# A change to a kernel

A Trainium2 kernel in raw Bass. Each change is traced through the code before it is run; then its result is given, and at the end why.

## The inputs

From the reference program:

~~~python
D_MODEL = 1024
BATCH = 1
SEQ = 1024
DEPTH = 2
N_A = DEPTH // 2
N_B = DEPTH - N_A
RET_HEADS = 4
RET_QK_DIM = D_MODEL // RET_HEADS
RET_V_DIM = 2 * D_MODEL // RET_HEADS
RET_CHUNK = 128
ROPE_BASE = 10000.0
RET_IN_WIDTH = 2 * RET_HEADS * RET_QK_DIM + 2 * RET_HEADS * RET_V_DIM
FOX_HEADS = 16
FOX_HEAD_DIM = D_MODEL // FOX_HEADS
Q_BLOCK = 128
FORGET_BIAS_CENTER = 2.0
D_FF = 4 * D_MODEL
EPS = 1e-6
MAX_POS_OFFSET = 4096
kernel_name = "yoco_retention_forgetting_attention_adaln"
_drawn_inputs = setup_inputs
def setup_inputs(seed: int = 0) -> dict:
    key = jax.random.key(seed)
    ks = jax.random.split(key, 24)
    f32 = jnp.float32
    D = D_MODEL
    def w(k, shape, fan_in, s=1.0):
        return jax.random.normal(k, shape, f32) * (s * fan_in ** -0.5)
    def gain(k, shape):
        return 1.0 + 0.02 * jax.random.normal(k, shape, f32)
    x = jax.random.normal(ks[0], (BATCH, SEQ, D), f32)
    c = jax.random.normal(ks[1], (BATCH, D), f32)
    offset = jax.random.randint(ks[2], (BATCH, 1), 0, MAX_POS_OFFSET, dtype=jnp.int32)
    positions = offset + jnp.arange(SEQ, dtype=jnp.int32)[None, :]
    return {
        "x": x,
        "c": c,
        "positions": positions,
        "norm_mix_gain": gain(ks[3], (DEPTH, D)),
        "norm_mlp_gain": gain(ks[4], (DEPTH, D)),
        "w_ada": w(ks[5], (DEPTH, D, 6 * D), D, 0.5),
        "b_ada": 0.02 * jax.random.normal(ks[6], (DEPTH, 6 * D), f32),
        "w_mlp_in": w(ks[7], (DEPTH, D, D_FF), D),
        "w_mlp_out": w(ks[8], (DEPTH, D_FF, D), D_FF),
        "ret_w_in": w(ks[9], (N_A, D, RET_IN_WIDTH), D),
        "ret_norm_gain": gain(ks[10], (N_A, RET_HEADS, RET_V_DIM)),
        "ret_w_out": w(ks[11], (N_A, RET_HEADS * RET_V_DIM, D), RET_HEADS * RET_V_DIM),
        "kv_norm_gain": gain(ks[12], (D,)),
        "kv_w_ada": w(ks[13], (D, 2 * D), D, 0.5),
        "kv_b_ada": 0.02 * jax.random.normal(ks[14], (2 * D,), f32),
        "kv_w": w(ks[15], (D, 2 * D + FOX_HEADS), D),
        "forget_bias": FORGET_BIAS_CENTER + 0.1 * jax.random.normal(ks[16], (FOX_HEADS,), f32),
        "k_norm_gain": gain(ks[17], (FOX_HEAD_DIM,)),
        "fox_w_in": w(ks[18], (N_B, D, 2 * D), D),
        "q_norm_gain": gain(ks[19], (N_B, FOX_HEAD_DIM)),
        "fox_w_out": w(ks[20], (N_B, D, D), D),
    }
def setup_inputs(seed=0):
    import zlib
    import numpy as np
    out = dict(_drawn_inputs(seed))
    spreads = {}
    factors = {'norm_mix_gain': 7.494,
     'norm_mlp_gain': 4.746,
     'ret_norm_gain': 8.0,
     'kv_norm_gain': 31.413,
     'kv_b_ada': 8.0,
     'forget_bias': 8.0,
     'k_norm_gain': 32.922,
     'q_norm_gain': 32.906}
    for name, (base, spread) in spreads.items():
        noise = np.random.default_rng([zlib.crc32(name.encode()), seed]).standard_normal(out[name].shape)
        drawn = base * np.exp(spread * noise) if base else spread * noise
        out[name] = __import__('jax').numpy.asarray(drawn.astype(out[name].dtype))
    for name, factor in factors.items():
        out[name] = (out[name] * factor).astype(out[name].dtype)
    return out
~~~

## The kernel

This version passes the check below. Parts that the changes do not touch are left out, as marked.

~~~python
from contextlib import ExitStack
import numpy as np
import concourse.bass as bass
from concourse import mybir
ALU = mybir.AluOpType
ACT = mybir.ActivationFunctionType
AX = mybir.AxisListType
F32 = mybir.dt.float32
F32R = mybir.dt.float32r
BF16 = mybir.dt.bfloat16
I32 = mybir.dt.int32
P = 128
D = 1024
S = 1024
KT = D // P
HALF = 512
# ... lines 17 to 24 left out
W_QK, W_V = 0, 8
W_RET = 16
W_MLP0 = 24
W_FK, W_FV = 28, 32
W_FQ, W_OG = 36, 40
W_FOX = 44
W_MLP1 = 48
A_QK, A_V, A_MLP0 = 8, 24, 56
A_FK, A_FF, A_FV, A_FQ, A_OG, A_MLP1, A_OUT = 60, 68, 69, 85, 93, 101, 105
# ... lines 34 to 36 left out
Z_RET, Z_MLP0, Z_FOX, Z_MLP1 = 0, 32, 36, 52
ZR_MLP1 = 36
# ... lines 39 to 44 stand in the diff
    def add(self, ins):
        ins.then_inc(self.sem, 1)
# ... lines 47 to 50 left out
    def loop(self, i, per, ahead=0):
# ... lines 52 to 57 left out
def build(nc, x, vec_a, vec_b, forget_bias, positions, w_ada, kv_w_ada, w_mlp_in, w_mlp_out, ret_w_in,
          ret_w_out, kv_w, fox_w_in, fox_w_out, ret_decay, out):
    with ExitStack() as ctx:
# ... lines 61 to 101 left out
        (misc,), (sq_high,), (q1_first, k1_first) = region(
            20 * 1024, [("misc", [P, 5, S], F32)], [("sq_high", [P, 2, S], F32R)], [("q1_first", [P, S], F32R), ("k1_first", [P, S], F32R)])
        (low_tiles,), (xb_hi, xb_lo) = region(
            8 * 1024, [("low_tiles", [P, 2, S], F32)], [("xb_hi", [P, S], F32R), ("xb_lo", [P, S], F32R)])
# ... lines 106 to 114 left out
        c_act = sb("c_act", [P, KT])
        lane_sum = sb("lane_sum", [P, P])
        ada_lanes = sb("ada_lanes", [P, 32])
# ... lines 118 to 127 left out
        rows_a, rows_b = low_tiles[0:112, 1, 0:P], low_tiles[0:67, 1, P:2 * P]
        wf_raw = low_tiles[:, 1, 2 * P:3 * P].rearrange("p (k n) -> p k n", n=FOX_HEADS)
        relu_out = low_tiles[:]
        t_stage = misc[:, 0:4, :].rearrange("p a (b n) -> p (a b) n", n=HALF)
        p_copy = low_tiles[:].rearrange("p a (b n) -> p (a b) n", n=HALF)
# ... lines 133 to 138 stand in the diff
        y_ret = misc[:, 0:2, :].rearrange("p a (b n) -> p (a b) n", n=HALF)
        y_sq = misc[:, 2, :].rearrange("p (b n) -> p b n", n=HALF)
        z_ret = misc[:, 3, :].rearrange("p (b n) -> p b n", n=HALF)
        rstd_ret = misc[:, 4, 0:HALF]
# ... lines 143 to 151 left out
        f_hi_row, f_lo_row, plus_row = (misc[0:FOX_HEADS, n, :] for n in (1, 0, 2))
        minus_row = low_tiles[0:FOX_HEADS, 1, :]
        MIX0_G, MLP_G, KV_G, RET_G, C_AT, KG, QG, FREQ = 0, 16, 32, 40, 56, 64, 65, 66
        ps = ctx.enter_context(nc.psum_tensor("ps", [P, 4, 2, HALF], F32))
# ... lines 156 to 161 stand in the diff
            return slice(hf * HALF, (hf + 1) * HALF)
        def h_item(b, pos):
# ... lines 164 to 194 left out
        ada_loaded = [sem(f"ada_loaded{i}") for i in range(2)]
# ... lines 196 to 204 left out
        ada_acc_done, ada_ps_done, ada_read = sem("ada_acc_done"), sem("ada_ps_done"), sem("ada_read")
        ada_turned = sem("ada_turned")
        angle_ready, c_trig_done = sem("angle_ready"), sem("c_trig_done")
        rot_done = sem("rot_done")
        hsq_ready, hsum_full = sem("hsq_ready"), sem("hsum_full")
        hsq_high_done, hsq_low_done = sem("hsq_high_done"), sem("hsq_low_done")
        hvar_ready, hrstd_done = sem("hvar_ready"), sem("hrstd_done")
# ... lines 212 to 223 left out
        f_log_hi, f_sum_lo, f_saved = sem("f_log_hi"), sem("f_sum_lo"), sem("f_saved")
        qk_hi_done, qk_lo_done = sem("qk_hi_done"), sem("qk_lo_done")
        qk_hi_saved = [sem(f"qk_hi_saved{i}") for i in range(2)]
# ... lines 227 to 231 left out
        s_full, s_read, max_split_done, max_loaded = (
# ... lines 233 to 255 left out
        HF0 = 4
# ... lines 257 to 298 left out
        V_ORDER, FV_ORDER = (0, 1, 2, 3, 4, 5, 6, 7), (2, 3, 4, 5, 6, 7, 0, 1)
# ... lines 300 to 304 left out
        FIRST_SRC = (1, 2, 4, 1, 2, 4)
# ... lines 306 to 323 left out
        for n, (b, i) in enumerate(P_OF):
# ... lines 325 to 327 left out
            for m in range(4):
                for at in ADDS[i]:
                    before = tile_adds.get((at, m), 0)
# ... lines 331 to 363 left out
        def split_part(t, first, count, n=HALF):
# ... lines 365 to 370 left out
        def in_batch(q, b, rows=sum_rows):
            raw = (lambda: raw_part(q, 0, 0, 8), lambda: rows(0, 2), lambda: rows(2, 2),
# ... lines 373 to 429 left out
        def _(sp):
# ... lines 431 to 433 left out
            def load_pair(p, slot, src, first=False):
                if not first:
                    sp.wait_ge(lo_done, p - 1)
                dst = w_raw[:, slot, :].rearrange("p (k m) -> p k m", k=src.shape[1])
                sp.dma_start(dst, src).then_inc(w_loaded[slot], 16)
            def in_pair(w, col):
                return in_w(w)[:, :, bass.ds(col, 256)]
            def out_pair(w, row, j):
                rows = w[bass.ds(row, 512), :].rearrange("(k p) n -> p k n", p=P)
# ... lines 443 to 455 stand in the diff
                        col = w * D + g * 256
                        sp.dma_start(slabs[g][:, w, 4 * x:4 * x + 4, :], in_w(w_ada[0])[:, 4 * x:4 * x + 4, col:col + 256])\
# ... lines 458 to 465 left out
            load_slab(2)
            sp.wait_ge(a_full, 7)
# ... lines 468 to 494 stand in the diff
                else:
                    sp.wait_ge(split_lo_done, in_split(0, q - 2, 3))
                dst = w_raw[:, q % 2, :].rearrange("p (k m) -> p k m", k=KT)
# ... lines 498 to 518 stand in the diff
                sp.dma_start(xT[quarter(n // 2, n % 2)], x_quarter(n // 2, n % 2)).then_inc(x_moved[n], 16)
            with sp.Fori(1, RET_HEADS) as h:
                for j in range(2):
                    load_pair(h * 2 + (W_RET + j), j, out_pair(ret_w_out, h * 512, j))
            def mlp_loads(base, layer, d_end):
# ... lines 524 to 528 left out
                def load_in(q):
# ... lines 530 to 534 left out
                    sp.dma_start(dst, in_pair(w_mlp_in[layer], 512 + 256 * q)).then_inc(in_loaded[q % 2], 16)
# ... lines 536 to 546 left out
                def load_a(b, n, parts=(0, 1)):
                    kh, mh, kp = SLABS[b], n // 2, n % 2
                    row, each = (0, 16)[b] * P, kh // 2
                    src = w_mlp_out[layer][row:row + 2 * kh * P, mh * HALF:mh * HALF + HALF]
                    src = src.rearrange("(k two p) n -> two p k n", two=2, p=P)[kp]
                    for x in parts:
                        dst = blk_a[n][:, x * each * HALF:(x + 1) * each * HALF].rearrange("p (k n) -> p k n", n=HALF)
                        sp.dma_start(dst, src[:, x * each:x * each + each, :]).then_inc(blk_a_loaded[n][x], 16)
# ... lines 555 to 583 left out
                load_pair(base + 2, 0, out_pair(w_mlp_out[layer], 28 * P, 0))
                load_pair(base + 3, 1, out_pair(w_mlp_out[layer], 28 * P, 1), first=True)
            mlp_loads(W_MLP0, 0, D_MLP0)
            sp.dma_start(wf_raw, in_w(kv_w)[:, :, 2 * D:2 * D + FOX_HEADS]).then_inc(small_loaded, 16)
# ... lines 588 to 599 stand in the diff
                    row = fox_tiles(h)[2][68 + n:69 + n, :].bitcast(F32)
                    sp.dma_start(row, max_rows[8 * n:8 * n + 8, :]).then_inc(max_loaded, 16)
            for g in range(2):
                for j in range(2):
                    load_pair(g * 2 + (W_FOX + j), j, out_pair(fox_w_out, g * 512, j))
                for h in range(9) if g == 0 else range(9, FOX_HEADS):
                    if h == 0:
                        sp.wait_ge(h_part_free, 1)
                        for dst, src in head_parts(1)[:4]:
                            sp.dma_start(dst, src).then_inc(second_qk_loaded, 16)
# ... lines 610 to 619 left out
        def _(pool):
# ... lines 621 to 626 left out
            for m in (ident, ident_b):
                if m is ident_b:
                    for t in range(3, 8):
                        pool.dma_start(xin[t], x[t * P:(t + 1) * P, :]).then_inc(stage_dma[t], 16)
                    pool.dma_start(misc[:, 4, :].bitcast(I32), positions.partition_broadcast(P)).then_inc(pos_loaded, 16)
# ... lines 632 to 649 left out
            def sum_squares(a):
                for hf in range(2):
                    squares_before, sums_before = 16 * a - 8 + 8 * hf, 13 * (a - 1) + 7 * hf
                    for k in range(1, 8 - hf):
# ... lines 654 to 656 left out
                        before = squared[:, 0, half(hf)] if k == 1 else rstd[:, half(hf)]
# ... lines 658 to 716 left out
            def mlp(layer):
                def load_b(e):
                    n = prod_of[e]
                    b, i = P_OF[n]
                    src, before, _ = src_of[e]
# ... lines 722 to 820 left out
            def prep(p, slot, first=False):
                act.wait_ge(w_loaded[slot], (p // 2) * 16 + 16 if isinstance(p, int) else p * 8 + (16 - 8 * slot))
                if not first:
                    act.wait_ge(w_begun, p)
                nc.scalar.activation(w_hi[:, slot, :], w_raw[:, slot, :], ACT.Copy).then_inc(hi_done, 1)
# ... lines 826 to 1291 left out
        def _(dve):
            step = Tally(dve_step)
            TT, TS, STT = nc.vector.tensor_tensor, nc.vector.tensor_scalar, nc.vector.scalar_tensor_tensor
            def chain(ins):
                step.add(ins)
                dve.wait_ge(dve_step, step.now())
            def prep(p, slot):
# ... lines 1299 to 1323 stand in the diff
                ins.then_inc(ada_read, 1)
            def modulation(b, scale_at, gain_at):
                STT(out=mod[:, b, :], in0=ada[:, scale_at:scale_at + KT], scalar=1.0,
                    in1=vec[:, gain_at:gain_at + KT], op0=ALU.add, op1=ALU.mult).then_inc(mod_done, 1)
                dve.wait_ge(mod_done, b + 4)
            def scaled(b, pos):
# ... lines 1330 to 1332 left out
                STT(out=h_temp(b, pos), in0=xT[:, k, half(hf)], scalar=mod[:, b, k:k + 1], in1=rstd[:, half(hf)],
                    op0=ALU.mult, op1=ALU.mult).then_inc(xn_ready, 1)
# ... lines 1335 to 1339 left out
            def normed(b, first, last):
                for pos in range(first, last):
                    scaled(b, pos)
                    if pos > first:
                        h_low(b, pos - 1)
                h_low(b, last - 1)
# ... lines 1346 to 1375 left out
            def part(g, x):
# ... lines 1377 to 1380 left out
                for k in range(4 * x, 4 * x + 4):
                    raw = slabs[g][:, :, k, :]
# ... lines 1383 to 1387 left out
                    ins = STT(out=ada_part, in0=raw, scalar=c_act[:, k:k + 1], in1=ada_part, op0=ALU.mult, op1=ALU.add)
# ... lines 1389 to 1392 left out
            def first_columns(g):
# ... lines 1394 to 1396 left out
                ins = TT(both(ada), mod_ps(g)[:, 0:4].rearrange("p (w k) -> p w k", k=2), both(bias_a), ALU.add)
# ... lines 1398 to 1441 left out
            chain(TS(turns, angle, 1 / TWO_PI, MAGIC, ALU.mult, ALU.add))
            chain(TS(posf, turns, MAGIC, None, ALU.subtract))
            for c in (c1, c2, c3):
                chain(STT(out=angle, in0=posf, scalar=-c, in1=angle, op0=ALU.mult, op1=ALU.add))
# ... lines 1446 to 1457 stand in the diff
                chain(TT(t2, x2, sinT[:], ALU.mult))
                step.add(TT(x1, x1, cosT[:], ALU.mult))
                chain(TT(x2, x2, cosT[:], ALU.mult))
                step.add(TT(x1, x1, t2, ALU.subtract))
                TT(x2, x2, t1, ALU.add).then_inc(rot_done, 1)
# ... lines 1463 to 1498 stand in the diff
                minus = (quarter(0, 0), quarter(0, 0), quarter(1, 0), quarter(1, 1))[i]
                at = quarter(*plus)
# ... lines 1501 to 1510 left out
            def gate_t_low(i):
                raw, hi, lo = gate_t_tiles(i)
                dve.wait_ge(split_hi_done, t_split(0, i))
                TT(lo, raw, hi.bitcast(F32), ALU.subtract).then_inc(split_lo_done, 1)
# ... lines 1515 to 1526 left out
            def gate_low(q, b):
                raw, hi, lo = in_batch(q, b, gate_sum_rows)
                dve.wait_ge(split_hi_done, in_split(0, q, b))
                TT(lo, raw, hi.bitcast(F32), ALU.subtract).then_inc(split_lo_done, 1)
            def gate_add(q, n):
# ... lines 1532 to 1535 left out
                    dve.wait_ge(stage_dma[T_SLOT + 1 - n], T_G + 16 * q)
# ... lines 1537 to 1558 stand in the diff
            gate_t_low(2)
# ... lines 1560 to 1590 stand in the diff
                STT(out=x_half, in0=bank[ring[q % 4]], scalar=ada[:, gate + q % 8:gate + q % 8 + 1],
                    in1=x_half, op0=ALU.mult, op1=ALU.add).then_inc(d_free, 1)
            def next_input(a, b, first, d_end, gate, ring, next_pair, scale_at, gain_at):
# ... lines 1594 to 1622 left out
                h_low(b, 6)
# ... lines 1624 to 1630 stand in the diff
                if first:
# ... lines 1632 to 1635 left out
                def scores(c):
                    dve.wait_ge(score_full, h * 4 + (c + 1))
                    TT(rs[:, c % 2, :], bank[4 + c % 2][:, 0:384], decay[:, 0:384], ALU.mult).then_inc(score_done, 1)
# ... lines 1639 to 1647 left out
                def state(c, d):
                    dve.wait_ge(kv_full, h * 6 + (2 * c + d + 1))
                    STT(out=ret_state[:, d, :], in0=ret_state[:, d, :], scalar=chunk_decay[:], in1=bank[6 + d],
                        op0=ALU.mult, op1=ALU.add).then_inc(state_done, 1)
                def z(hf, v):
# ... lines 1653 to 1658 left out
                    STT(out=z_ret[:, v % 2, :], in0=y_ret[:, v, :], scalar=gain_now[:, v:v + 1],
                        in1=rg[:, v, cols], op0=ALU.mult, op1=ALU.mult).then_inc(y_used, 1)
                    dve.wait_ge(y_used, h * 8 + (4 * hf + v + 1))
                    dve.wait_ge(yrstd_done, h * 2 + (hf + 1))
                    TT(z_ret[:, v % 2, :], z_ret[:, v % 2, :], rstd_ret, ALU.mult).then_inc(z_ready, 1)
# ... lines 1664 to 1669 left out
                def add_squares(hf, v):
# ... lines 1671 to 1673 left out
                    before = y_sq[:, 0, :] if v == 1 else y_acc
# ... lines 1675 to 1725 left out
            def mlp(layer, w_base, a_base, z_base, ready_base, gate):
                def square(s, j, out):
                    dve.wait_ge(a_free, s * 4 + (a_base + j + 1))
                    src = relu_out[:, j % 2, :]
                    if len(out.shape) == 3:
                        src = src.rearrange("p (b n) -> p b n", n=HALF)
# ... lines 1732 to 1743 left out
                def token_sums(i):
# ... lines 1745 to 1751 left out
                    for k in range(4) if i else ():
                        if i == 2:
                            t3 = xT[:, k, half(1)]
                            dve.wait_ge(in_sum_done, t_summed(layer + 1, 1))
                            ins = STT(out=t3, in0=xT[:, 4 + k, half(1)], scalar=shift_diff[:, k:k + 1], in1=t3,
# ... lines 1757 to 1924 left out
            def head_norms(trips, w_base, a_base, u_base, gain_at, tiles_free, between=None, begun=False):
# ... lines 1926 to 1929 left out
                def low(u, j):
                    dve.wait_ge(qk_hi_done, u + (j + 1))
                    TT(stage[:, j, :], stage[:, j, :], qk_hi[:, j % 2, :].bitcast(F32), ALU.subtract)\
                        .then_inc(qk_lo_done, 1)
# ... lines 1934 to 1960 left out
            def forget_weights_low():
                nc.vector.memset(wf[:].bitcast(F32), 0.0).then_inc(wf_zero_lo, 1)
                dve.wait_ge(wf_hi_done, 1)
# ... lines 1964 to 1975 stand in the diff
            STT(out=f_soft, in0=f_val, scalar=-1.0, in1=f_val, op0=ALU.mult, op1=ALU.max).then_inc(f_sum_lo, 1)
            nc.vector.memset(f_one, 1.0)
            dve.wait_ge(f_log_hi, 2)
            chain(STT(out=f_soft, in0=f_val, scalar=0.0, in1=f_soft, op0=ALU.min, op1=ALU.subtract))
            nc.vector.tensor_tensor_scan(f_val, f_one, f_soft, 0.0, ALU.mult, ALU.add).then_inc(f_sum_lo, 1)
# ... lines 1981 to 1988 left out
            def row_max(h, t):
# ... lines 1990 to 1992 left out
                if h == 0:
                    nc.vector.tensor_reduce(neg_max[:, i:i + 1], tile[:, 0:w], AX.X, ALU.max, negate=True)\
                        .then_inc(s_read, 1)
                else:
                    nc.vector.tensor_tensor_reduce(out=tile[:, 0:w], in0=tile[:, 0:w], in1=row_mask[:, S - w:S],
                                                   scale=-1.0, scalar=3e38, op0=ALU.add, op1=ALU.min,
                                                   accum_out=neg_max[:, i:i + 1]).then_inc(s_read, 1)
            def split_max(h):
                dve.wait_ge(s_read, h * 9 + 8)
# ... lines 2002 to 2004 left out
            def copy_max(h):
                dve.wait_ge(s_full, h * 9 + 9)
                nc.vector.tensor_copy(max_rows, score_pair(h, 8)[0:16, 0:P]).then_inc(s_read, 1)
            def y_gate(h, n):
# ... lines 2009 to 2014 left out
                TT(y_fox[mine, cols], bank[6 + n][mine, :], log_sum[sums, n, :], ALU.mult).then_inc(y_read, 1)
# ... lines 2016 to 2018 left out
                TT(y_fox[mine, cols], y_fox[mine, cols], fog[mine, cols], ALU.mult).then_inc(y_gated, 1)
            def z_low(pr, n):
                cols = slice(HALF * n, HALF * (n + 1))
                dve.wait_ge(z_hi_done, Z_FOX + pr * 2 + n + 1)
                TT(z_lo[:, pr % 4, cols], y_fox[:, cols], z_hi[:, pr % 4, cols].bitcast(F32), ALU.subtract)\
# ... lines 2024 to 2030 stand in the diff
            for t in (4, 5):
# ... lines 2032 to 2042 left out
            def next_max(h, tiles):
                if h + 1 < FOX_HEADS:
# ... lines 2045 to 2050 stand in the diff
                    next_max(h, (6, 7))
                else:
# ... lines 2053 to 2083 left out
        def _(pe):
            MM = nc.tensor.matmul
            mean_of_all = mean_all[:, 0:1].broadcast_to([P, P])
            def split_product(outs, hi, lo, b_hi, b_lo, k, last_k, begin, end, first_k=0):
                first, last = k == first_k, k == last_k
# ... lines 2089 to 2148 left out
            def ada_sums(chunk, ada_ps=ada_ps):
                pe.wait_ge(ada_turned, chunk)
                pe.wait_ge(ada_read, chunk)
                MM(ada_ps[:, 0:32], lane_sum[:], ada_lanes[:], start=True, stop=True,
                   skip_group_check=True).then_inc(ada_ps_done, 1)
# ... lines 2154 to 2230 left out
            def v_unit(i, w_base, a_base, order, between=None, upper_free=None):
                for slot in range(2):
                    pe.wait_ge(lo_done, i * 2 + (w_base + slot + 1))
                    for n, t in enumerate(order):
                        if slot == 0 and n in (0, 2):
                            pe.wait_ge(a_free, i * 8 + (a_base - (n == 0)))
                        if slot == 0 and t == 4 and upper_free:
                            pe.wait_ge(*upper_free)
                        tokens = slice(t * P, (t + 1) * P)
                        for k in range(4):
                            kt, cols = slot * 4 + k, slice(k * HALF, (k + 1) * HALF)
                            m = MM(bank[t], h_hi[:, kt, tokens], w_hi[:, slot, cols], start=kt == 0, stop=False)
                            if n == 0 and k == 0:
                                m.then_inc(w_begun, 1)
                            MM(bank[t], h_hi[:, kt, tokens], w_lo[:, slot, cols], start=False, stop=False)
                            m = MM(bank[t], h_lo[:, kt, tokens], w_hi[:, slot, cols], start=False, stop=kt == KT - 1)
                        if slot == 1:
                            m.then_inc(a_full, 1)
                        if slot == 1 and t == 5 and between:
                            pe.wait_ge(a_free, i * 8 + (a_base + 1))
                            between()
# ... lines 2252 to 2275 left out
            def in_body(i, w_base, a_base, after=None, b=None, between=None, half_way=None):
                if b is not None:
                    in_two_units(i * 2 + w_base, 0, i * 4 + a_base, a_base % 2, b, between or half_way)
                    for j in (2, 3):
                        in_unit(i * 2 + (w_base + 1), 1, j % 2, i * 4 + (a_base + j), (a_base + j) % 2)
                        if after and j == 2:
                            after(0)
                            after(1)
                    return
                for j in range(4):
                    in_unit(i * 2 + (w_base + j // 2), j // 2, j % 2, i * 4 + (a_base + j), (a_base + j) % 2)
                    if after and j:
                        after(j - 1)
                if after:
                    after(3)
# ... lines 2291 to 2318 left out
            for j in (2, 3):
                in_unit(W_QK + 1, 1, j % 2, A_QK + j, (A_QK + j) % 2)
            in_two_units(W_QK + 2, 0, A_QK + 4, A_QK % 2, 0)
# ... lines 2322 to 2338 stand in the diff
                def turn(c):
                    if c == 0 and first:
# ... lines 2341 to 2380 left out
                                   start=b == 0, stop=b == 1)
                        m.then_inc(kv_full, 1)
# ... lines 2383 to 2389 stand in the diff
                    for vt in range(VT):
                        for b, cols in ((0, slice(P, P + C)), (1, slice(0, P))):
# ... lines 2392 to 2408 left out
                    pe.wait_ge(ysq_added, h * 6 + (3 * hf + 3))
                    MM(bank[7 if hf else 4], mean_of_all, y_acc, start=True, stop=True).then_inc(yvar_full, 1)
# ... lines 2411 to 2417 stand in the diff
                turn(1)
                across(1)
# ... lines 2420 to 2443 left out
            def mlp(layer, w_base, a_base, d_base, z_base, b, between, after):
                def product(n):
                    i, at = P_OF[n][1], (n + 1) % 2 * 4
                    for e in pieces_of[n]:
# ... lines 2448 to 2450 left out
                        for k in range(2):
                            first = e == pieces_of[n][0] and k == 0
                            last = e == pieces_of[n][-1] and k == 1
# ... lines 2454 to 2488 left out
            def head_sums(u, j):
                pe.wait_ge(hsq_low_done, u + (j + 1))
                if j >= 2:
                    pe.wait_ge(hvar_ready, u + (j - 1))
# ... lines 2493 to 2495 left out
                m.then_inc(hsum_full, 1)
# ... lines 2497 to 2506 left out
            for k in range(KT):
                for hf in range(2):
                    for h in (h_hi, h_lo):
                        m = MM(bank[2 * (A_FF % 2) + hf], wf[:, k, :], h[:, k, half(hf)], start=k == 0 and h is h_hi,
# ... lines 2511 to 2518 stand in the diff
                job, i = h * 9 + t, 7 - t
                a1, b1, a2, b2 = fox_tiles(h)
                if t == 0 and h == 0:
                    pe.wait_ge(hvar_ready, 16)
# ... lines 2523 to 2530 left out
                if job >= 2:
                    pe.wait_ge(s_read, job - 1)
# ... lines 2533 to 2541 left out
            def max_transpose(h):
                pe.wait_ge(max_split_done, h * 2 + 2)
                pe.wait_ge(s_read, h * 9 + 7)
# ... lines 2545 to 2560 left out
            def values(h, n):
# ... lines 2562 to 2574 left out
                MM(bank[6 + hf][:, HALF - w:HALF], keys, probs[:, probs_slot(e), 0:w],
                   start=b == 0, stop=n in (HF0 - 1, NF - 1)).then_inc(pv_done, 1)
# ... lines 2577 to 2598 left out
            for i in range(2):
                for j in range(4 if i == 0 else 2):
# ... lines 2601 to 2606 stand in the diff
            for h in range(FOX_HEADS):
                logits(h, 0)
                logits(h, 1)
# ... lines 2610 to 2615 stand in the diff
                        if n == transpose_at(h):
                            max_transpose(h + 1)
                    values(h, n)
                if h % 8 == 7:
                    g = h // 8
                    pe.wait_ge(s_read, min(h + 2, FOX_HEADS) * 9)
# ... lines 2622 to 2643 left out
def kernel(x, c, positions, norm_mix_gain, norm_mlp_gain, w_ada, b_ada, w_mlp_in, w_mlp_out, ret_w_in,
# ... lines 2645 to 2651 left out
    ahead = np.arange(S)[None, :] - np.arange(P)[:, None]
# ... lines 2653 to 2676 left out
~~~

## The check

Each version is built for the chip and then run in the instruction-level simulator with its race detector on. The run must end, and the outputs must be finite and agree with the reference within bounds. A version can fail by a data race, a semaphore race, a deadlock, NaN or inf, wrong values, a read of memory that it has not written, or a refusal by the build. The simulator fills memory that was never written with NaN and refuses most reads of bytes that still belong to an earlier tile. The race detector takes semaphore waits and drains, with what follows from them, as order. Queue order serves between TensorE's matmuls and transposes, except in the row-tile case below; on another engine it does not order a compute instruction's write after an earlier compute instruction's read, whatever the distance. It also counts as data races, when nothing orders them, two engines on one PSUM bank and 32-partition quadrant, reads included; two matmuls from different row tiles of one tiling mode into one bank and quadrant; and two Pool instructions in which different Q7 cores both read or both write the same 16 partitions, the cores being counted from each operand's start partition. A wait on an engine's compute instruction covers its earlier compute instructions. Most reads of SBUF or PSUM bytes last written under another tensor's name are refused, padding included.

## Change 1, to the kernel above

~~~diff
--- before.py
+++ after.py
@@ -39,6 +39,7 @@
 E_QK, E_V, E_FK, E_FV, E_FQ, E_OG = 16, 80, 80, 112, 112, 144
 T_V, T_G, T_FK, T_FV, T_FQ = 16, 144, 272, 272, 336
 ADA0, ADA1, ADAKV = 0, 48, 96
+CHUNK_AT = {2: 2, 3: 3, 4: 4, 5: 5, 6: 6, 7: 7, 8: 12, 9: 13, 10: 8, 11: 9, 12: 10, 13: 11}
 class Tally:
     def __init__(self, sem):
         self.sem, self.n, self.run = sem, 0, 0
@@ -133,6 +134,7 @@
         c22_kept = misc[:, 4, 0:HALF]
         ada_raw = misc[:, 0:2, :]
         ada_acc = misc[:, 2, :]
+        ada_raw_fv, ada_acc_fv = misc[:, 3:5, :], low_tiles[:, 1, :]
         ada_part = low_tiles[:, 1, HALF:S].rearrange("p (a n) -> p a n", n=2 * P)
         slab_m, slab_s = (t[:, 0:4, :].rearrange("p (w a) (b n) -> p w (a b) n", w=2, n=2 * P) for t in (misc, stage))
         slabs = (slab_h[:], slab_m, slab_s, slab_t[:])
@@ -156,6 +158,7 @@
         pair = [ps[:, b, :, :].rearrange("p a n -> p (a n)") for b in range(4)]
         bank = [ps[:, b // 2, b % 2, :] for b in range(8)]
         ada_ps, ada_ps_v, ada_ps_g = bank[6], bank[0], bank[3]
+        ada_ps_fv, ada_ps_og, ada_ps_fox = bank[2], bank[4], bank[7]
         def stat_ps(a, hf):
             return bank[hf + (4 if a == 3 else 0)]
         def half(hf):
@@ -443,13 +446,18 @@
                 return rows[:, :, j * 512:(j + 1) * 512]
             def half_pair(w, j, col):
                 return w[j * 512:(j + 1) * 512, bass.ds(col, 512)].rearrange("(k p) n -> p k n", p=P)
-            def ada_load(chunk, k, w, col):
-                if isinstance(chunk, int) and chunk == 2 and k < 2:
+            def ada_load(at, k, raw=ada_raw):
+                chunk = CHUNK_AT[at]
+                if (at, k) < (2, 2):
                     sp.wait_ge(columns_full, 4)
                 else:
-                    sp.wait_ge(ada_acc_done, chunk * 8 + (k - 17))
-                sp.dma_start(ada_raw[:, k % 2, :], w[k * P:(k + 1) * P, bass.ds(col, 1024)])\
-                  .then_inc(ada_loaded[k % 2], 16)
+                    sp.wait_ge(ada_acc_done, at * 8 + (k - 17))
+                w = kv_w_ada if chunk >= 12 else w_ada[chunk // 6]
+                col = chunk % 6 * 1024
+                sp.dma_start(raw[:, k % 2, :], w[k * P:(k + 1) * P, col:col + 1024]).then_inc(ada_loaded[k % 2], 16)
+            def ada_loads(at, first, last, raw=ada_raw):
+                for k in range(first, last):
+                    ada_load(at, k, raw)
             def load_slab(g):
                 for x in range(2):
                     for w in range(2):
@@ -468,27 +476,32 @@
             sp.wait_ge(sq_ready, 7)
             load_pair(1, 1, in_pair(ret_w_in, 256), first=True)
             load_slab(3)
-            def body(p, srcs, chunk, w_a, col_a, ahead=False):
-                if ahead:
-                    for j in range(2):
-                        load_pair(p + (2 + j), j, srcs[j])
-                for j in range(2):
-                    if not ahead:
-                        load_pair(p + (2 + j), j, srcs[j])
-                    for k in range(4 * j, 4 * j + 4):
-                        ada_load(chunk, k, w_a, col_a)
-            body(W_QK, [in_pair(ret_w_in, 512 + 256 * j) for j in range(2)], 2, w_ada[0], 2048, True)
-            with sp.Fori(1, 3) as i:
-                body(i * 2 + W_QK, [in_pair(ret_w_in, i * 512 + 512 + 256 * j) for j in range(2)],
-                     i + 2, w_ada[0], i * 1024 + 2048)
+            def key_pair(p):
+                load_pair(p, p % 2, in_pair(ret_w_in, 256 * p))
+            def value_pair(p):
+                load_pair(p, p % 2, half_pair(ret_w_in, p % 2, 2048 + (p - W_V) // 2 * 512))
             def x_quarter(hf, kh):
                 return x_s[4 * kh:4 * kh + 4, :, half(hf)].rearrange("k p n -> p k n")
-            body(W_V - 2, [half_pair(ret_w_in, j, 2048) for j in range(2)], 5, w_ada[0], 5120)
+            key_pair(2)
+            key_pair(3)
+            ada_loads(2, 0, 4)
+            key_pair(4)
+            ada_loads(2, 4, 8)
+            key_pair(5)
+            key_pair(6)
+            ada_loads(3, 0, 4)
+            key_pair(7)
+            ada_loads(3, 4, 8)
+            value_pair(W_V)
+            ada_loads(4, 0, 4)
+            value_pair(W_V + 1)
+            ada_loads(4, 4, 8)
             for n in range(4):
                 sp.dma_start(x_quarter(n // 2, n % 2), xT[quarter(n // 2, n % 2)]).then_inc(x_moved[n], 16)
-            with sp.Fori(0, 3) as i:
-                body(i * 2 + W_V, [half_pair(ret_w_in, j, i * 512 + 2560) for j in range(2)],
-                     i + 6, w_ada[1], i * 1024)
+            for i in range(3):
+                for j in range(2):
+                    value_pair(W_V + 2 * i + 2 + j)
+                    ada_loads(5 + i, 4 * j, 4 * j + 4)
             def load_gate(q):
                 if q < 2:
                     sp.wait_ge(lo_done, W_V + 7 + q)
@@ -498,21 +511,14 @@
                 sp.dma_start(dst, in_pair(ret_w_in, 4096 + 256 * q)).then_inc(in_loaded[q % 2], 16)
             for j in range(2):
                 load_gate(j)
-                for k in range(4 * j, 4 * j + 4):
-                    ada_load(9, k, w_ada[1], 3072)
             for q in range(NG):
-                w_a, col_a = ((w_ada[1], 4096), (w_ada[1], 5120), (kv_w_ada, 0), (kv_w_ada, 1024))[q // 2]
-                k0 = 4 * (q % 2)
-                for k in range(k0, k0 + 2):
-                    ada_load(10 + q // 2, k, w_a, col_a)
+                ada_loads(8 + q // 4, q % 4 * 2, q % 4 * 2 + 2)
                 if q + 2 < NG:
                     load_gate(q + 2)
                 else:
                     j = q + 2 - NG
                     sp.wait_ge(split_lo_done, in_split(0, q, 3))
                     load_pair(W_RET + j, j, out_pair(ret_w_out, 0, j), first=True)
-                for k in range(k0 + 2, k0 + 4):
-                    ada_load(10 + q // 2, k, w_a, col_a)
             sp.wait_ge(c_added, added(0, NG - 1, 3))
             sp.wait_ge(ret_second_loaded, 48)
             for n in range(4):
@@ -588,12 +594,27 @@
             with sp.Fori(0, 2) as i:
                 for j in range(2):
                     load_pair(i * 2 + (W_FK + j), j, in_pair(kv_w, i * 512 + 256 * j))
-            with sp.Fori(0, 2) as i:
-                for j in range(2):
-                    load_pair(i * 2 + (W_FV + j), j, half_pair(kv_w, j, i * 512 + 1024))
-            with sp.Fori(0, 4) as i:
-                for j in range(2):
-                    load_pair(i * 2 + (W_FQ + j), j, in_pair(fox_w_in, i * 512 + 256 * j))
+            def fv_pair(n):
+                load_pair(W_FV + n, n % 2, half_pair(kv_w, n % 2, n // 2 * 512 + 1024))
+            def fox_pair(n):
+                load_pair(W_FQ + n, n % 2, in_pair(fox_w_in, n * 256))
+            fv_pair(0)
+            fv_pair(1)
+            for j in range(2):
+                sp.wait_ge(qk_hi_saved[j], 64)
+            ada_loads(10, 0, 4, ada_raw_fv)
+            fv_pair(2)
+            ada_loads(10, 4, 8, ada_raw_fv)
+            fv_pair(3)
+            ada_loads(11, 0, 4, ada_raw_fv)
+            fox_pair(0)
+            ada_loads(11, 4, 8, ada_raw_fv)
+            for n in range(1, 8):
+                fox_pair(n)
+            sp.wait_ge(hsum_full, 16)
+            sp.wait_ge(f_saved, 160)
+            ada_loads(12, 0, 8)
+            ada_loads(13, 0, 8)
             def save_max(h):
                 sp.wait_ge(s_read, h * 9 + 9)
                 for n in range(2):
@@ -1299,25 +1320,27 @@
                 dve.wait_ge(hi_done, p + 1)
                 TT(w_lo[:, slot, :], w_raw[:, slot, :], w_hi[:, slot, :].bitcast(F32), ALU.subtract)\
                     .then_inc(lo_done, 1)
-            def ada_tile(chunk, k):
-                dve.wait_ge(ada_loaded[k % 2], (chunk - 2) * 64 + (16 * (k // 2) + 16))
-                raw = ada_raw[:, k % 2, :]
+            def ada_tile(at, k, ring=ada_raw, acc=ada_acc):
+                dve.wait_ge(ada_loaded[k % 2], (at - 2) * 64 + (16 * (k // 2) + 16))
+                raw = ring[:, k % 2, :]
                 if k == 0:
-                    ins = TS(ada_acc, raw, c_act[:, 0:1], None, ALU.mult)
+                    ins = TS(acc, raw, c_act[:, 0:1], None, ALU.mult)
                 else:
-                    dve.wait_ge(ada_acc_done, chunk * 8 + (k - 16))
-                    ins = STT(out=ada_acc, in0=raw, scalar=c_act[:, k:k + 1], in1=ada_acc,
-                              op0=ALU.mult, op1=ALU.add)
+                    dve.wait_ge(ada_acc_done, at * 8 + (k - 16))
+                    ins = STT(out=acc, in0=raw, scalar=c_act[:, k:k + 1], in1=acc, op0=ALU.mult, op1=ALU.add)
                 ins.then_inc(ada_acc_done, 1)
                 if k == KT - 1:
-                    ada_turn(chunk)
-            def ada_turn(chunk):
-                dve.wait_ge(ada_acc_done, chunk * 8 - 8)
-                nc.vector.tensor_reduce(ada_lanes[:], ada_acc.rearrange("p (b n) -> p b n", n=32), AX.X, ALU.add,
+                    ada_turn(at, acc)
+            def ada_turn(at, acc):
+                dve.wait_ge(ada_acc_done, at * 8 - 8)
+                nc.vector.tensor_reduce(ada_lanes[:], acc.rearrange("p (b n) -> p b n", n=32), AX.X, ALU.add,
                                         apply_transpose=True).then_inc(ada_turned, 1)
-            def ada_lane_columns(chunk, src=ada_ps):
-                dve.wait_ge(ada_ps_done, chunk - 1)
-                cols = bass.ds(chunk * 8, 8)
+            def ada_tiles(at, first, last, ring=ada_raw, acc=ada_acc):
+                for k in range(first, last):
+                    ada_tile(at, k, ring, acc)
+            def ada_lane_columns(at, src=ada_ps):
+                dve.wait_ge(ada_ps_done, at - 1)
+                cols = slice(CHUNK_AT[at] * 8, CHUNK_AT[at] * 8 + 8)
                 for a in range(4):
                     rows = slice(32 * a, 32 * a + 32)
                     ins = TT(ada[rows, cols], src[rows, a:32:4], bias_a[rows, cols], ALU.add)
@@ -1446,12 +1469,11 @@
             TS(sinT[:], angle, PI, -PI, ALU.min, ALU.max).then_inc(angle_ready, 1)
             dve.wait_ge(angle_ready, 1)
             STT(out=cosT[:], in0=sinT[:], scalar=-1.0, in1=sinT[:], op0=ALU.mult, op1=ALU.max).then_inc(angle_ready, 1)
-            def ada_tiles(chunk, j):
-                for k in ((0, 1, 2), (3, 4, 5), (6, 7), ())[j]:
-                    ada_tile(chunk, k)
             dve.wait_ge(c_trig_done, 3)
             def rotary(unit, j):
                 dve.wait_ge(a_free, unit + (A_QK + j + 2))
+                if unit + j:
+                    dve.wait_ge(rot_done, (unit + j) // 2)
                 x1, x2 = stage[:, j, :], stage[:, j + 1, :]
                 t1, t2 = stage[:, T_SLOT, :], stage[:, T_SLOT + 1, :]
                 step.add(TT(t1, x1, sinT[:], ALU.mult))
@@ -1463,36 +1485,27 @@
             def first_trip():
                 prep(W_QK + 2, 0)
                 rotary(0, 0)
-                for k in range(3):
-                    ada_tile(2, k)
+                ada_tiles(2, 0, 3)
                 rotary(0, 2)
             def second_trip():
                 prep(W_QK + 3, 1)
-                for k in range(3, KT):
-                    ada_tile(2, k)
+                ada_tiles(2, 3, 8)
                 rotary(4, 0)
                 prep(W_QK + 4, 0)
-                for k in range(4):
-                    ada_tile(3, k)
+                rotary(4, 2)
                 ada_lane_columns(2)
-                for k in range(4, KT):
-                    ada_tile(3, k)
-                rotary(4, 2)
-            def qk_trip(i, before=None):
-                for j in range(4):
-                    if j % 2 == 0:
-                        prep(i * 2 + (W_QK + j // 2 + 1), (j // 2 + 1) % 2)
-                    if before and j == 1:
-                        before()
-                    ada_tiles(i + 2, j)
-                    if j == 3:
-                        ada_lane_columns(i + 2)
-                    if j % 2:
-                        rotary(i * 4, j - 1)
+            def later_trip(i):
+                prep(i * 2 + (W_QK + 1), 1)
+                ada_tiles(i + 1, 0, 6)
+                rotary(i * 4, 0)
+                prep(i * 2 + (W_QK + 2), 0)
+                ada_tiles(i + 1, 6, 8)
+                rotary(i * 4, 2)
+                ada_lane_columns(i + 1)
             first_trip()
             second_trip()
-            qk_trip(2, before=lambda: ada_lane_columns(3))
-            qk_trip(3)
+            later_trip(2)
+            later_trip(3)
             def gate_t_sums(i):
                 out = xT[(quarter(0, 0), quarter(1, 1), quarter(1, 0), quarter(0, 1))[i]]
                 plus = ((1, 0), (1, 1), (1, 1), (0, 1))[i]
@@ -1537,22 +1550,21 @@
                 TT(g_tiles[:, row, :], gate_banks(q)[at], g_kept[kept], ALU.add).then_inc(c_added, 1)
             def v_trip(i):
                 prep(i * 2 + (W_V + 1), 1)
-                for k in range(KT):
-                    ada_tile(i + 6, k)
                 if i < 3:
+                    ada_tiles(5 + i, 0, 8)
                     prep(i * 2 + (W_V + 2), 0)
             v_trip(0)
             for n in range(4):
                 dve.wait_ge(x_moved[n], 16)
             gate_t_sums(0)
-            ada_lane_columns(6, ada_ps_v)
+            ada_lane_columns(5, ada_ps_v)
             v_trip(1)
             gate_t_sums(2)
-            ada_lane_columns(7, ada_ps_v)
+            ada_lane_columns(6, ada_ps_v)
             v_trip(2)
             gate_t_sums(1)
             gate_t_sums(3)
-            ada_lane_columns(8, ada_ps_v)
+            ada_lane_columns(7, ada_ps_v)
             gate_t_low(0)
             v_trip(3)
             gate_sums(0)
@@ -1560,31 +1572,26 @@
             gate_t_low(1)
             gate_low(0, 0)
             gate_low(0, 1)
-            ada_lane_columns(9, ada_ps_v)
             gate_low(0, 2)
             gate_t_low(3)
             gate_low(0, 3)
             for q in range(NG):
-                chunk = 10 + q // 2
                 if q:
                     gate_low(q, 3)
                 if q + 1 < NG:
                     gate_sums(q + 1)
                     gate_low(q + 1, 0)
-                if q and q % 2 == 0:
-                    ada_lane_columns(chunk - 1, ada_ps_g)
-                for k in range(4 * (q % 2), 4 * (q % 2) + 2):
-                    ada_tile(chunk, k)
+                if q == 4:
+                    ada_lane_columns(8, ada_ps_g)
+                ada_tiles(8 + q // 4, q % 4 * 2, q % 4 * 2 + 2)
                 if q + 1 < NG:
                     gate_low(q + 1, 1)
                 for n in range(3):
                     gate_add(q, n)
                 if q + 1 < NG:
                     gate_low(q + 1, 2)
-                for k in range(4 * (q % 2) + 2, 4 * (q % 2) + 4):
-                    ada_tile(chunk, k)
             prep(W_RET, 0)
-            ada_lane_columns(13, ada_ps_g)
+            ada_lane_columns(9, ada_ps_g)
             def add_job(d_job, q, gate, ring):
                 dve.wait_ge(d_full, d_job + (q + 1))
                 x_half = xT[:, q % 8, half(q // 8)]
@@ -1624,7 +1631,7 @@
                 h_low(b, 7)
                 dve.wait_ge(rstd_done, 2 * a + 1 + FIRST_ROOTS)
                 normed(b, 8, 16)
-            dve.wait_ge(ada_read, 14)
+            dve.wait_ge(ada_read, 10)
             def ret_head(h, add, first=False):
                 chain(nc.vector.tensor_copy(gain_now[:], vec[:, bass.ds(h * VT + RET_G, VT)]))
                 decay, q_scale = (rdec_first, qdec_first) if first else (rdec, qdec)
@@ -1964,12 +1971,21 @@
                 dve.wait_ge(small_loaded, 64)
                 TT(wf[:, :, 32:32 + H16], wf_raw, wf[:, :, 0:H16].bitcast(F32), ALU.subtract).then_inc(wf_zero_lo, 1)
             head_norms(2, W_FK, A_FK, 0, KG, (stat_full, 5 + FIRST_ROOTS), forget_weights_low)
-            for n in range(1, 5):
-                prep(W_FV + n, n % 2)
+            fv_places = ada_raw_fv, ada_acc_fv
+            prep(W_FV + 1, 1)
+            ada_tiles(10, 0, 8, *fv_places)
+            prep(W_FV + 2, 0)
+            ada_tiles(11, 0, 4, *fv_places)
+            ada_lane_columns(10, ada_ps_fv)
+            ada_tiles(11, 4, 8, *fv_places)
+            prep(W_FV + 3, 1)
+            prep(W_FV + 4, 0)
             for j in range(4):
                 dve.wait_ge(stage_dma[j], E_FV)
             modulation(3, ADA1 + 8, MIX0_G + 8)
-            normed(3, 0, 16)
+            normed(3, 0, 8)
+            ada_lane_columns(11, ada_ps_fv)
+            normed(3, 8, 16)
             f_val, f_soft, f_one = (misc[0:H16, n, :] for n in (0, 1, 2))
             dve.wait_ge(a_free, A_FF + 1)
             chain(TT(f_val, f_val, misc[32:32 + H16, 0, :], ALU.add))
@@ -2024,7 +2040,11 @@
                     .then_inc(z_lo_done, 1)
             prep(W_OG + 1, 1)
             nc.vector.memset(fv_first[:, :, 64:128], 1.0).then_inc(ones_set, 1)
+            ada_tiles(12, 0, 8)
             prep(W_OG + 2, 0)
+            ada_tiles(13, 0, 4)
+            ada_lane_columns(12, ada_ps_og)
+            ada_tiles(13, 4, 8)
             for t in range(4):
                 row_max(0, t)
             prep(W_OG + 3, 1)
@@ -2045,6 +2065,8 @@
                     for t in tiles:
                         row_max(h + 1, t)
             for h in range(FOX_HEADS):
+                if h == 0:
+                    ada_lane_columns(13, ada_ps_fox)
                 if h % 8 == 0:
                     next_max(h, (0, 1, 2, 3, 4, 5))
                     y_gate(h, 0)
@@ -2322,17 +2344,16 @@
             in_unit(W_QK + 3, 1, 0, A_QK + 6, A_QK % 2)
             ada_sums(2)
             in_unit(W_QK + 3, 1, 1, A_QK + 7, (A_QK + 1) % 2)
-            in_body(2, W_QK, A_QK, b=0, half_way=lambda hf, k: ada_sums(3) if (hf, k) == (0, KT - 1) else None)
+            in_body(2, W_QK, A_QK, b=0)
+            ada_sums(3)
+            in_body(3, W_QK, A_QK, b=0)
             ada_sums(4)
-            in_body(3, W_QK, A_QK, b=0)
-            ada_sums(5)
-            with pe.Fori(0, 4) as i:
-                pe.wait_ge(ada_read, i + 6)
-                v_unit(i, W_V, A_V, V_ORDER, lambda: ada_sums(i + 6, ada_ps=ada_ps_v))
-            pe.wait_ge(ada_read, 10)
+            for i in range(4):
+                pe.wait_ge(ada_read, i + 5)
+                v_unit(i, W_V, A_V, V_ORDER, (lambda: ada_sums(i + 5, ada_ps=ada_ps_v)) if i < 3 else None)
             for q in range(NG):
                 in_products(0, q, ((A_V + 25, A_V + 26, A_V + 27), (A_MLP0, 0, 0)), gate_t_tiles, gate_banks,
-                            (lambda: ada_sums(9 + q // 2, ada_ps=ada_ps_g)) if q and q % 2 == 0 else None)
+                            (lambda: ada_sums(8, ada_ps=ada_ps_g)) if q == 4 else None)
             def ret_head(h, after=None, first=False):
                 def of(c):
                     return (rq_first, rk_first, rv_first) if first and c < 2 else (rq, rk, rv)
@@ -2383,7 +2404,7 @@
                 def inside(c):
                     pe.wait_ge(score_done, h * 4 + (c + 1))
                     if c == 0 and first:
-                        pe.wait_ge(ada_read, 14)
+                        pe.wait_ge(ada_read, 10)
                     if c == 2:
                         pe.wait_ge(y_copied, h * 8 + 4)
                     v, at = of(c)[2], C * (c % 2)
@@ -2411,7 +2432,7 @@
                 turn(0)
                 score(0)
                 if first:
-                    ada_sums(13, ada_ps=ada_ps_g)
+                    ada_sums(9, ada_ps=ada_ps_g)
                 state(0)
                 score(1)
                 inside(0)
@@ -2511,8 +2532,11 @@
                                stop=k == KT - 1 and h is h_lo)
             m.then_inc(a_full, 1)
             sums_of_last_two(4)
-            with pe.Fori(0, 2) as i:
-                v_unit(i, W_FV, A_FV, FV_ORDER, upper_free=(hvar_ready, 8))
+            for i in range(2):
+                if i:
+                    pe.wait_ge(ada_read, 11)
+                v_unit(i, W_FV, A_FV, FV_ORDER, lambda: ada_sums(10 + i, ada_ps=ada_ps_fv), upper_free=(hvar_ready, 8))
+            pe.wait_ge(ada_read, 12)
             in_body(0, W_FQ, A_FQ, lambda j: head_sums(8, j), 3)
             in_body(1, W_FQ, A_FQ, lambda j: head_sums(12, j), 3, after_trip(8))
             def score_tile(h, t):
@@ -2601,6 +2625,11 @@
                     in_unit(i * 2 + (W_OG + j // 2), j // 2, j % 2, i * 4 + (A_OG + j), (A_OG + j) % 2)
                     if (i, j) == (0, 0):
                         sums_of_last_two(12)
+                    if (i, j) == (0, 2):
+                        pe.wait_ge(hvar_ready, 16)
+                        ada_sums(12, ada_ps=ada_ps_og)
+                    if (i, j) == (0, 3):
+                        pe.wait_ge(ada_read, 13)
                     for t in {(0, 3): (0, 1), (1, 0): (2, 3), (1, 1): (4, 5)}.get((i, j), ()):
                         score_tile(0, t)
             last_og_units()
@@ -2610,6 +2639,11 @@
                 for n in range(NF):
                     if n + 2 < NF:
                         logits(h, n + 2)
+                    if (h, n) == (0, 0):
+                        pe.wait_ge(s_read, 9)
+                        ada_sums(13, ada_ps=ada_ps_fox)
+                    if (h, n) == (0, HF0):
+                        pe.wait_ge(ada_read, 14)
                     if h + 1 < FOX_HEADS:
                         for t in tiles_at(h, n):
                             score_tile(h + 1, t)
~~~

### Trace

1. The diff in order.
- `CHUNK_AT`: position `at` 2..13 maps to an `ada` column chunk; 12 and 13 go to positions 8 and 9, and 8..11 go to 10..13.
- New names: `ada_raw_fv` = `misc[:, 3:5, :]`, `ada_acc_fv` = `low_tiles[:, 1, :]`, and banks 2, 4, 7 as `ada_ps_fv/og/fox`.
- SP: `ada_load`/`ada_loads`; weight pairs interleaved by hand for QK, V, gates, FV and FQ; new waits on `qk_hi_saved`, `hsum_full` and `f_saved`.
- DVE: `ada_tile`, `ada_turn` and `ada_lane_columns` take position, ring and accumulator; the trips are rebuilt; `rotary` gains a `rot_done` wait; `ada_read` 14 becomes 10; positions 10, 11 move to FV and 12, 13 to OG and the first fox head.
- PE: `ada_sums` calls moved, with new `ada_read` waits 11, 12, 13, 14.

2. Counts. Tile (at, k) raises `ada_acc_done` to (at-2)*8+k+1. Load (at, k) waits for at*8+k-17, the tile two steps back: (2,2) waits 1, (6,3) waits 34, (13,7) waits 94. Tile (6,3) makes 36 and tile (6,1) makes 34, so the slot is free. `ada_loaded[k%2]` gains 64 per position; (11,0) needs 9*64+16 = 592. These agree.

3. Does the QK order hang? SP issues pairs 2, 3, then (2,0..3); (2,3) needs count 2, and `first_trip` does tiles 0..2. Pair 4 needs `lo_done` 3, from prep 2. Then (2,4..7), with prep 3 before tiles 3..7 on DVE. Pair 5 needs 4, pair 6 needs 5, which is prep 4 in `second_trip`. In the middle trip, pair 7 needs 6 (prep 5, ahead of tiles (3,0..5)), and pair 8 needs 7 (prep 6, ahead of tiles (3,6..7)); load (3,7) needs count 14, tile (3,5), met before prep 6. Pair 9 needs prep 7, ahead of tiles (4,0..5). No cycle.

4. V and gates. Pair 10 needs prep 8, pair 11 needs prep 9, and `v_trip(0)` issues prep 9 before `ada_tiles(5, 0, 8)`. Units 0..2 sum positions 5..7 with `ada_read` waits 5, 6, 7; unit 3 waits 8 and sums nothing. Gates take two tiles per q: q 0..3 is position 8, q 4..7 is position 9. `ada_sums(8)` comes at q == 4, `ada_sums(9)` in the first head. The `ada_read` wait of 10 follows `ada_lane_columns(9)`. Consistent.

5. Columns: positions 10, 11 give chunks 8, 9 (`ADA1` 48 + 16..31), including the `ADA1 + 8` that `modulation(3, ...)` needs: chunk 7, position 7, cols 56..63, ready long before. KV chunks 12, 13 are now positions 8, 9, before the fox part. Right addresses.

6. Rotary temporaries: is `t1`, read by the last `TT(x2, x2, t1, ...)`, overwritten too early by the next rotary? The new `dve.wait_ge(rot_done, (unit + j) // 2)` takes unit+j = 2, 4, 6 to 1, 2, 3, so the earlier rotary is finished.

7. The accumulator itself. `ada_turn` reads `acc` in a `tensor_reduce`; the next position's k == 0 writes `acc` with a TS. That tile waits only on `ada_loaded[0]`; the `ada_acc_done` wait belongs to k > 0. What separates reduce and TS, place by place?
- 2 to 3: `rotary(4, 0)` contains `chain` waits on later DVE work, and a wait covers earlier instructions.
- 3 to 4: `rotary` again, then `ada_lane_columns(3)`, whose `ada_ps_done` follows PE's `ada_turned` wait.
- 4 to 5, 5 to 6, 6 to 7, 7 to 8, 8 to 9: the matching `ada_lane_columns` stands before the next k == 0 each time. These close.

8. 10 to 11. DVE issues `prep(W_FV + 1, 1)`, `ada_tiles(10, 0, 8, *fv_places)` ending in the reduce over `low_tiles[:, 1, :]`, `prep(W_FV + 2, 0)`, then `ada_tiles(11, 0, 4, ...)`, whose first instruction writes `low_tiles[:, 1, :]`. `ada_lane_columns(10, ada_ps_fv)` comes only afterwards. Does any wait between cover the reduce?
- `ada_loaded[0]` at 592: load (11,0) waited for `ada_acc_done` 88-17 = 71, tile (10,6). Not the reduce.
- SP's preceding `fv_pair(3)`, p = 35, waited for `lo_done` 34, which is prep 33, ahead of the tiles on DVE.
- `prep(34)` waits for `hi_done` 35. ACT's `prep` waits for `w_loaded` and `w_begun` 34, the first matmul of slot 1 in `v_unit(0)`. PE reaches `ada_sums(10)`, the only printed waiter on `ada_turned` there, at slot 1, t == 5, after that increment.
- ACT's neighbouring lines are left out, but DVE increments nothing between the reduce's own `ada_turned` and this `prep`, so only a wait on `ada_turned` could carry the order, and the printed one is PE's.
The prep's TT stands between, but its completion is not awaited before the TS. Queue order on DVE does not order a write after an earlier read for the detector. The reduce's read and the TS's write of the same 1024 columns are unordered.

9. 12 to 13 has the same shape: `ada_tiles(12, 0, 8)`, `prep(W_OG + 2, 0)`, `ada_tiles(13, 0, 4)`. Load (13,0) waits for 87, tile (12,6). `hi_done` 43 rests on `w_begun` 42, the start of `in_unit` (0,2), while `ada_sums(12)` follows that unit. Again unordered, on `misc[:, 2, :]`.

10. Remaining places. Lanes: `ada_turn(11)` overwrites `ada_lanes` after `ada_lane_columns(10)`, so PE has read them. PE waits `ada_read` 11 before `v_unit(1)`; DVE gets there with loads (11,0..3) only, so no hang. Bank 2 is the first of FV_ORDER, finished by t == 5 of slot 1, and PE waits for `a_free` before `between()`; `ada_read` 11 and 12 guard its reuse. Bank 7 for position 13 has `s_read` 9 before and `ada_read` 14 before `values` from HF0 on. `misc` rows 0..2 reused by position 12 wait for `f_saved` 160.

11. The counts, addresses and bank handovers trace through. Two accumulator reuses, at 10 to 11 and 12 to 13, lack the wait that all earlier handovers have. The first is met on every schedule, since no chain of waits reaches the reduce. The forecast is a data race on `low_tiles[:, 1, :]` between `tensor_reduce` of position 10 and the TS of position 11.

Verdict before the run: it fails with a data race (chance of passing: 10 in 100).

### Result

The version failed with a data race.

~~~text
RaceCondition: Single-core race (core 0)
WRITE(misc) without proper synchronization with prior op READ(misc) which is DVE instruction #1185, but this WRITE is only synchronized with DVE instructions through #1184. The current op is SDMA packets on HWDGE queue of SP (qSPDynamicHW) engines 0,1,2,3,4,5,6,7,8,9,10,11,12,13,14,15 (#177 on engine 0).
Prior Instruction I-7734 : DVE TensorTensor wait:S[qk_hi_done]>=8 out=[dt.float32@stage_set+3072:[[6144, 128], [1, 1024]]] in=[dt.float32@stage_set+3072:[[6144, 128], [1, 1024]], dt.float32@misc_set+4096:[[5120, 128], [1, 1024]]] op=AluOpType.subtract  update:S[qk_lo_done]++1
Current Instruction I-407 :  SP DMACopy wait:S[ada_acc_done]>=64 out=[dt.float32@misc_set+4096:[[5120, 128], [1, 1024]]] in=[dt.float32@w_ada_set+7079936:[[6144, 128], [1, 1024]]] queue=qSPDynamicHW mode=Copy oob_is_err=True cce_op=AluOpType.bypass single_packet=False ant_dge_precooked=True  update:S[ada_loaded1]+=16
~~~

## Trying a fix

The blocked write is load (10, 1): 80 + 1 - 17 gives its `ada_acc_done` wait of 64, and element 4096 is `misc` row 4, the second slot of `ada_raw_fv`. The prior read is `low` in `head_norms` at u + j + 1 = 8, which takes `qk_hi[:, 1, :]` there. The new loop waits for `qk_hi_saved`, which likely covers the saving DMAs but not DVE's subtraction. `ada_loads(10, 0, 4, ada_raw_fv)` set this off; it needs `qk_lo_done` at 8, two trips of four, on SP before both slots. An unawaited DVE read also precedes a write at the handovers of steps 8 and 9: the reduces of positions 10 and 12 read the accumulator that the next TS overwrites. `ada_turned` at 10 and 12, the counts `ada_sums` uses, closes these before each TS.

~~~diff
--- before.py
+++ after.py
@@ -603,4 +603,5 @@
             for j in range(2):
                 sp.wait_ge(qk_hi_saved[j], 64)
+            sp.wait_ge(qk_lo_done, 8)
             ada_loads(10, 0, 4, ada_raw_fv)
             fv_pair(2)
@@ -1976,4 +1977,5 @@
             ada_tiles(10, 0, 8, *fv_places)
             prep(W_FV + 2, 0)
+            dve.wait_ge(ada_turned, 10)
             ada_tiles(11, 0, 4, *fv_places)
             ada_lane_columns(10, ada_ps_fv)
@@ -2043,4 +2045,5 @@
             ada_tiles(12, 0, 8)
             prep(W_OG + 2, 0)
+            dve.wait_ge(ada_turned, 12)
             ada_tiles(13, 0, 4)
             ada_lane_columns(12, ada_ps_og)
~~~

The eighth `low` stands in `head_norms`, ahead of every tile of position 10 on DVE, so the SP wait can be met and covers both ring slots. The two `ada_turned` waits follow their reduces on the same engine and cannot block on later work. The first fault may have hidden others: left-out users of `low_tiles` row 1, of `misc` rows 0 to 2, or of banks 2, 4 and 7. These keep the odds moderate. Chance of passing: 66 in 100.

The patched version failed with a data race.

~~~text
RaceCondition: Single-core race (core 0)
WRITE(q1_first) without proper synchronization with prior op WRITE(misc) that updates ada_loaded0 to 656, but this WRITE only waited on ada_loaded0 >= 640. Both are SDMA packets (numbered per (queue, engine) ring, over the whole run, in the order their producers registered them): prior is packets on HWDGE queue of SP (qSPDynamicHW) engines 0,1,2,3,4,5,6,7,8,9,10,11,12,13,14,15 (#202 on engine 0); current is packets on SWDGE queue 0 (qPoolDynamic) engines 0,1,2,3,4,5,6,7,8,9,10,11,12,13,14,15 (#214 on engine 0): different DMA queues, and nothing but a waited semaphore orders packets across queu [cut]
[cut]
~~~

### A second try, on top of the first

The first fault is gone: its cause held, and a second fault that it hid now shows. `ada_loaded0` at 656 is 10 * 64 + 16, load (12, 0) into `misc` row 0. The other write is a Pool DMA into `q1_first`, which with `k1_first` lies in that region, likely rows 0 and 1, as head 0's tiles; its issuing line is left out. Waiting for `hsum_full` and `f_saved` shows the old contents are finished, not that the rows are unclaimed, and `score_tile(0, ...)` starts in OG while position 13 still uses the ring. A semaphore alone cannot make both contents fit, so positions 12 and 13 need other rows or an earlier time. They fit in FV before `modulation(3, ...)`, in `ada_raw_fv`, `ada_acc_fv` and bank 2. The message is cut after the queues.

~~~diff
--- before.py
+++ after.py
@@ -159,5 +159,5 @@
         bank = [ps[:, b // 2, b % 2, :] for b in range(8)]
         ada_ps, ada_ps_v, ada_ps_g = bank[6], bank[0], bank[3]
-        ada_ps_fv, ada_ps_og, ada_ps_fox = bank[2], bank[4], bank[7]
+        ada_ps_fv = bank[2]
         def stat_ps(a, hf):
             return bank[hf + (4 if a == 3 else 0)]
@@ -611,10 +611,8 @@
             fox_pair(0)
             ada_loads(11, 4, 8, ada_raw_fv)
+            ada_loads(12, 0, 8, ada_raw_fv)
+            ada_loads(13, 0, 8, ada_raw_fv)
             for n in range(1, 8):
                 fox_pair(n)
-            sp.wait_ge(hsum_full, 16)
-            sp.wait_ge(f_saved, 160)
-            ada_loads(12, 0, 8)
-            ada_loads(13, 0, 8)
             def save_max(h):
                 sp.wait_ge(s_read, h * 9 + 9)
@@ -1983,10 +1981,13 @@
             prep(W_FV + 3, 1)
             prep(W_FV + 4, 0)
+            ada_lane_columns(11, ada_ps_fv)
+            ada_tiles(12, 0, 8, *fv_places)
+            ada_lane_columns(12, ada_ps_fv)
+            ada_tiles(13, 0, 8, *fv_places)
+            ada_lane_columns(13, ada_ps_fv)
             for j in range(4):
                 dve.wait_ge(stage_dma[j], E_FV)
             modulation(3, ADA1 + 8, MIX0_G + 8)
-            normed(3, 0, 8)
-            ada_lane_columns(11, ada_ps_fv)
-            normed(3, 8, 16)
+            normed(3, 0, 16)
             f_val, f_soft, f_one = (misc[0:H16, n, :] for n in (0, 1, 2))
             dve.wait_ge(a_free, A_FF + 1)
@@ -2043,10 +2044,5 @@
             prep(W_OG + 1, 1)
             nc.vector.memset(fv_first[:, :, 64:128], 1.0).then_inc(ones_set, 1)
-            ada_tiles(12, 0, 8)
             prep(W_OG + 2, 0)
-            dve.wait_ge(ada_turned, 12)
-            ada_tiles(13, 0, 4)
-            ada_lane_columns(12, ada_ps_og)
-            ada_tiles(13, 4, 8)
             for t in range(4):
                 row_max(0, t)
@@ -2069,6 +2065,4 @@
                         row_max(h + 1, t)
             for h in range(FOX_HEADS):
-                if h == 0:
-                    ada_lane_columns(13, ada_ps_fox)
                 if h % 8 == 0:
                     next_max(h, (0, 1, 2, 3, 4, 5))
@@ -2540,5 +2534,7 @@
                     pe.wait_ge(ada_read, 11)
                 v_unit(i, W_FV, A_FV, FV_ORDER, lambda: ada_sums(10 + i, ada_ps=ada_ps_fv), upper_free=(hvar_ready, 8))
-            pe.wait_ge(ada_read, 12)
+            ada_sums(12, ada_ps=ada_ps_fv)
+            ada_sums(13, ada_ps=ada_ps_fv)
+            pe.wait_ge(ada_read, 14)
             in_body(0, W_FQ, A_FQ, lambda j: head_sums(8, j), 3)
             in_body(1, W_FQ, A_FQ, lambda j: head_sums(12, j), 3, after_trip(8))
@@ -2629,9 +2625,4 @@
                     if (i, j) == (0, 0):
                         sums_of_last_two(12)
-                    if (i, j) == (0, 2):
-                        pe.wait_ge(hvar_ready, 16)
-                        ada_sums(12, ada_ps=ada_ps_og)
-                    if (i, j) == (0, 3):
-                        pe.wait_ge(ada_read, 13)
                     for t in {(0, 3): (0, 1), (1, 0): (2, 3), (1, 1): (4, 5)}.get((i, j), ()):
                         score_tile(0, t)
@@ -2643,9 +2634,4 @@
                     if n + 2 < NF:
                         logits(h, n + 2)
-                    if (h, n) == (0, 0):
-                        pe.wait_ge(s_read, 9)
-                        ada_sums(13, ada_ps=ada_ps_fox)
-                    if (h, n) == (0, HF0):
-                        pe.wait_ge(ada_read, 14)
                     if h + 1 < FOX_HEADS:
                         for t in tiles_at(h, n):
~~~

Positions 12 and 13 now end before FQ writes `qk_hi` again, because PE waits for `ada_read` 14 before the FQ units. Each `ada_lane_columns` separates a reduce from the next TS, and bank 2 is free after position 11. SP needs only tiles that stand before `fox_pair(1)`, so no cycle appears. The removed OG and head waits guarded only the moved work. Left-out users of `low_tiles` row 1 or bank 2 remain the risk. Chance of passing: 77 in 100.

The patched version passed the check.

The run reports no race in the patched version, which was not run on a chip. It cures both faults but gives up the overlap of positions 12 and 13 with OG and the first head. The `ada_turned` wait was not tested alone. "cannot make both contents fit" is too strong: as far as the printed lines show, Pool could wait for `ada_acc_done` 96 before it writes `q1_first`. "Each `ada_lane_columns`" does not separate 10 from 11; `ada_turned` does. The message puts `q1_first` over `misc` row 0, which load (12, 0) writes; the row of `k1_first` was a guess.

## Why change 1 failed

The Trainium skill's architecture page says that engines synchronise only through semaphores, so waits, direct or through a chain, must order the loads after each earlier reader of the rows and before each later claimant. Before the change the ring held only `misc` rows 0 and 1, and PE's wait for `ada_read` 14 in the first `ret_head` ended it long before FV. Nothing in the code bounds the gap on a chip: harm is possible but not shown.

The trace in hindsight. The outcome was reached by a wrong cause. Step 1 listed the new wait on `qk_hi_saved`, but no step asked who else reads `misc[:, 3:5, :]`. Step 11's forecast of a race on `low_tiles[:, 1, :]` is false as to what is reported. Step 10 let `f_saved` 160 stand for the reuse of `misc` rows 0..2 and did not ask about `q1_first` and `k1_first`, the second fault. Step 5 is false in "including the `ADA1 + 8`": chunks 8 and 9 are columns 64..79, while that slice is 56..63, chunk 7. The accumulator fault of steps 8 and 9 is likely one that the race detector would report, but no run reported it. The patched version closes it with `ada_turned` 10 before tile (11, 0) and `ada_lane_columns(12, ada_ps_fv)` before (13, 0). Step 8 also leaned on ACT lines left out.

To carry over. When a DMA ring moves into a buffer that another stage used, list every reader of those rows and every later writer that claims them. A wait for the copy out of the buffer does not by itself cover a compute engine that reads the same rows.
